# A change to a kernel

A Trainium2 kernel in raw Bass. Each change is traced through the code before it is run; then its result is given, and at the end why.

## The inputs

From the reference program:

~~~python
D_MODEL = 1024
BATCH = 1
SEQ = 512
DEPTH = 1
CHUNK = 64
Q_BLOCK = 128
CONV_DIM = D_MODEL // 2
CONV_WIDTH = 3
N_HEADS = 8
NOPE_DIM = 64
ROPE_DIM = 32
V_DIM = 64
Q_LORA = 384
KV_LORA = 256
ROPE_THETA = 10000.0
D_FF = 2816
PLE_DIM = 256
EPS = 1e-6
QK_DIM = NOPE_DIM + ROPE_DIM
SPLIT_SIZES = (CONV_DIM, CONV_DIM, CONV_DIM, Q_LORA, KV_LORA, ROPE_DIM, D_MODEL, D_MODEL)
N_IN = CONV_DIM * 3 + Q_LORA + KV_LORA + ROPE_DIM + 2 * D_MODEL
DEPTH_2 = 2
N_A_LAYERS = DEPTH_2 // 2
N_B_LAYERS = DEPTH_2 - N_A_LAYERS
MEM_LEN = 256
MEM_HEADS = 4
MEM_HEAD_DIM = 64
MEM_W = MEM_HEADS * MEM_HEAD_DIM
MIX_W = D_MODEL
MAIN_W = MIX_W - MEM_W
GLA_HEADS = 4
GLA_DV = MAIN_W // GLA_HEADS
GLA_DK = GLA_DV // 2
GLA_RANK = 16
GLA_GATE_NORM = 16.0
GLA_CHUNK = 16
NSA_HEADS = 12
NSA_GROUPS = 4
NSA_HEAD_DIM = MAIN_W // NSA_HEADS
NSA_REP = NSA_HEADS // NSA_GROUPS
CMP_BLOCK = 32
CMP_STRIDE = 16
CMP_HIDDEN = 128
SEL_BLOCK = 64
SEL_TOPK = 16
WINDOW = 512
Q_BLOCK_2 = 64
def setup_inputs(seed=0):
    out = dict(first_inputs(seed))
    for name, value in second_inputs(seed + 1).items():
        if name != "x":
            out[name + "_2"] = value
    return out
def setup_inputs(seed=0):
    import zlib
    import numpy as np
    out = dict(_drawn_inputs(seed))
    spreads = {}
    factors = {'g_q_lat': 8.0,
     'g_kv_lat': 7.558,
     'b_ffn_conv': 7.341,
     'mem_2': 2.972,
     'norm_mix_2': 8.0,
     'norm_mem_2': 8.0,
     'w_mem_kv_2': 2.954,
     'norm_ffn_2': 8.0,
     'conv_b_2': 8.0,
     'gla_w_gate_up_2': 4.158,
     'gla_b_gate_2': 37.217,
     'gla_out_norm_2': 8.0,
     'kv_norm_2': 24.841,
     'cmp_pos_2': 32.265,
     'cmp_b1_2': 176.815,
     'cmp_b2_2': 200.0,
     'rel_bias_2': 12.988,
     'final_norm_2': 22.89}
    for name, (base, spread) in spreads.items():
        noise = np.random.default_rng([zlib.crc32(name.encode()), seed]).standard_normal(out[name].shape)
        drawn = base * np.exp(spread * noise) if base else spread * noise
        out[name] = jnp.asarray(drawn.astype(out[name].dtype))
    for name, factor in factors.items():
        out[name] = (out[name] * factor).astype(out[name].dtype)
    return out
~~~

## The kernel

This version passes the check below. Parts that the changes do not touch are left out, as marked.

~~~python
from contextlib import ExitStack
import numpy as np
import concourse.bass as bass
from concourse import mybir
P = 128
S = 512
TT = S // P
D = 1024
KD = D // P
EPS = 1e-6
NEG = -1e30
CONV = 512
KC_ = CONV // P
# ... lines 14 to 21 left out
MEM = 256
MH, MDH = 4, 64
GH, GDK, GDV, GR = 4, 96, 192, 16
QUAD = 32
NH, NG, NDH = 12, 4, 64
# ... lines 27 to 31 left out
RING = 4
RAW = 2
UNIT = 1024
# ... lines 35 to 40 stand in the diff
WIDE = 3
TW = 640
# ... lines 43 to 53 left out
    units, at = [], UNIT
# ... lines 55 to 61 left out
def _cols(w, first, n=P):
# ... lines 63 to 71 left out
def weight_units(a):
# ... lines 73 to 93 left out
    at = 3 * CONV
# ... lines 95 to 98 left out
    turned = np.concatenate([r[:, h:], r[:, :h]], 1)
# ... lines 100 to 127 left out
    for first in range(2 * nk, 2 * nk + 2 * nv, 256):
# ... lines 129 to 152 left out
    at, where = 0, {}
# ... lines 154 to 162 left out
COL, N_COL = _column_layout()
# ... lines 164 to 168 left out
    def put(name, v, step=1, shift=0):
        m = np.asarray(v, np.float32).reshape(-1, P).T
        at = COL[name] + shift
        out[:, at:at + step * m.shape[1]:step] = m
# ... lines 173 to 194 left out
        at = COL[f"pos{i}"]
        out[:, at:at + LP] = a["cmp_pos_2"][i].reshape(LP, P).T
        at = COL[f"w2_{i}"]
# ... lines 198 to 269 left out
class Count:
    def __init__(self, eng):
        self.eng, self.n, self.loop = eng, {}, None
    def did(self, ins, sem, wait=True):
        ins.then_inc(sem, 1)
        self.n[sem] = self.n.get(sem, 0) + 1
        if wait:
            self.eng.wait_ge(sem, self.at(sem))
    def tell(self, sem):
        self.eng.sem_inc(sem, 1)
        self.n[sem] = self.n.get(sem, 0) + 1
    def at(self, sem):
        n = self.n.get(sem, 0)
# ... lines 283 to 288 left out
    def leave(self, turns):
        _, start, per = self.loop
        for sem, n in self.n.items():
            made = n - start.get(sem, 0)
            assert made == per.get(sem, 0), (sem.name, made)
            self.n[sem] = start.get(sem, 0) + turns * made
        self.loop = None
def build_program(nc, weights, x_t, p_t, mem_t, cols, rws, positions, rel, wgate, consts, chunk, buckets,
# ... lines 297 to 307 left out
    x_at = base[0]
# ... lines 309 to 314 left out
    u_at = base[0]
# ... lines 316 to 327 left out
    cosr, sinr = (nc.alloc_sbuf_tensor_at(name, [P, S], F32, offset=mkt_at + at) for name, at in (("cosr", 4096), ("sinr", 6144)))
    decay = fix("decay", [P, GH * TT])
    osum = fix("osum", [P, GH * TT])
    KB = 1024
    arena = -(-base[0] // KB) * KB
# ... lines 333 to 339 stand in the diff
    sg = put("sg", [P, 2 * KD, S], 0)
    lat = put("lat", [P, 5, S], 32 * KB)
# ... lines 342 to 351 left out
    pos_i = nc.alloc_sbuf_tensor_at("pos_i", [P, S], I32, offset=arena + 32 * KB)
    ang = put("ang", [P, 3, S], 34 * KB)
    relv = put("relv", [P, 16], 42 * KB)
    bk = put("bk", [P, TW], 42 * KB + 64)
# ... lines 356 to 361 stand in the diff
    y_d = nc.alloc_sbuf_tensor_at("y_d", [P, KD, S], F32, offset=x_at + 16 * KB)
    p_f = nc.alloc_sbuf_tensor_at("p_f", [P, 2, S], F32, offset=x_at)
    p_hi = nc.alloc_sbuf_tensor_at("p_hi", [P, 2, S], F32R, offset=x_at + 4 * KB)
    p_lo = nc.alloc_sbuf_tensor_at("p_lo", [P, 2, S], F32R, offset=x_at + 8 * KB)
# ... lines 366 to 395 left out
    pairs = put("pairs", [P, 3 * NH], 10 * KB)
# ... lines 397 to 399 left out
    kc = put("kc", [P, 2, 64], 52 * KB)
    gt = put("gt", [P, TT, 3 * NH], 52 * KB + 1280)
# ... lines 402 to 407 stand in the diff
    pt_c = [sq[:, 0, :], sq[:, 1, :], sqsum[:, :]]
    z = [put(f"z{j}", [P, NG, S], (12 + 8 * j) * KB) for j in range(2)]
# ... lines 410 to 412 left out
    acc = ctx.enter_context(nc.psum_tensor("acc", [P, 4, S], F32))
    sc = ctx.enter_context(nc.psum_tensor("sc", [P, 2, S], F32))
    pp = ctx.enter_context(nc.psum_tensor("pp", [P, 2, S], F32))
    ptp, pv = pp[:, 0, :], pp[:, 1, :]
    pvs = [ptp[:, :], pv[:, :]]
# ... lines 418 to 424 left out
    ident, ones = const[:, 0:P], const[:, P:2 * P]
# ... lines 426 to 437 left out
    sem = {n: ctx.enter_context(nc.semaphore(n)) for n in names}
# ... lines 439 to 442 left out
    def causal(heads, dest, **more):
        offs = [sum(range(i + 1)) * P for i in range(TT)]
        items = [[dict(q=[q(i)], k=k(slice(0, (i + 1) * P)), n=(i + 1) * P, bias=bias[:, S - (i + 1) * P:S],
                       off=offs[i]) for i in range(TT)] for q, k, bias, v in heads]
        turns = [[[dict(v=v(b), src=[offs[i] + b * P for i in range(b, TT)]) for b in together]
                  for together in ((0,), (2,), (1, 3))] for q, k, bias, v in heads]
        return dict(items=items, turns=turns, dest=dest, opens=True, closes=True, gate=None, compressed=None) | more
    def latent_couples():
        for pair in range(HA // 2):
# ... lines 452 to 454 left out
    def memory_couples(mq, layer):
        for pair in range(MH // 2):
            items, turns = [], []
            for e in range(2):
                p, hd = slice(e * MDH, (e + 1) * MDH), 2 * pair + e
                items.append([dict(q=[mq[p, pair, i * P:(i + 1) * P]], k=mkt[layer][p, pair, :], n=MEM,
                                   bias=zeros, off=MEM * i) for i in range(TT)])
                turns.append([[dict(v=mv[layer][:, b, hd * MDH:(hd + 1) * MDH],
                                    src=[MEM * i + b * P for i in range(TT)])] for b in range(MEM // P)])
            yield dict(items=items, turns=turns, dest=(xhi, xlo, 6 + pair), opens=True, closes=True, gate=None,
                       compressed=None)
    def branch_couples():
        def half(e):
            return slice(e * NDH, (e + 1) * NDH)
        for pair in range(NH // 2):
            t = pair // REP
            for b in range(2):
                heads = [(lambda i, e=e: qn[half(e), pair, i * P:(i + 1) * P],
                          lambda keys, e=e: kn[b][half(e), t, keys], toep[:, 2 * pair + e, :],
                          lambda kb, e=e: vn[b][:, kb, (2 * t + e) * NDH:(2 * t + e + 1) * NDH]) for e in range(2)]
# ... lines 475 to 485 stand in the diff
                c.update(item=n["item"], turn=n["turn"], pv=n["pv"], pair=n["pair"], copy={}, before=before)
                before = c
                n["item"] += 2 * rounds
                for k in range(len(c["turns"][0])):
                    for e in range(2):
                        who = "dve" if e and not aside(c, k) else "act"
# ... lines 492 to 518 stand in the diff
            return range(len(self.couples) + LAG)
        def stages(self, n):
            return self.couple(n), self.couple(n - LAG)
    def third(c):
        return c is not None and len(c["turns"][0]) == 3
    def place(c, k):
        sizes = [P * sum(len(x["src"]) for x in parts) for parts in c["turns"][0]]
# ... lines 526 to 536 stand in the diff
            return 0
        return max([before["pv"] + j + 1 for j in range(len(before["turns"][0]))
                    if place(before, j)[0] < a1 and a0 < place(before, j)[1]], default=0)
    def turned_of(c, j, e):
        before, x = c["held"], c["items"][e][j]
# ... lines 542 to 545 left out
    plan_a = Plan(latent_couples(), None)
    branches = list(branch_couples())
    plan_2 = Plan(branches[:2] + list(memory_couples(mq2, 1)) + branches[2:], plan_a)
    block = ctx.enter_context(nc.Block(no_gpsimd_drain=False))
    @block.sync
    def _(sp):
# ... lines 552 to 576 left out
    def _(pool):
        def split(unit, j, turn, used):
            pool.wait_ge(loaded[j], turn)
            if used is not None:
                pool.wait_ge(sem["w_used"], used)
# ... lines 582 to 615 left out
        def add_squares(made, first, last):
            for k in range(first, last):
# ... lines 618 to 621 left out
                else:
                    pool.wait_ge(sem["ss_added"], made + k)
                    ins = nc.gpsimd.tensor_tensor(sqsum[:, :], sqsum[:, :], of, ALU.add)
                ins.then_inc(sem["ss_added"], 1)
        def normalise(plan, s):
# ... lines 627 to 634 stand in the diff
        def compressed(j):
            pool.wait_ge(sem["cr_ready"], j + 1)
            p_ = s_c[:, j, :].rearrange("p (a b) -> p a b", b=32)
            r = cst[:, j, 2, :].unsqueeze(2).to_broadcast([P, 16, 32])
# ... lines 639 to 645 stand in the diff
        add_squares(SQ_UP0, KD // 2, KD)
# ... lines 647 to 656 left out
        for pair in range(2):
# ... lines 658 to 666 left out
        for j in range(3):
# ... lines 668 to 674 stand in the diff
            nc.gpsimd.tensor_tensor(h[:, k, :], h[:, k, :], tmp[:, :], ALU.mult).then_inc(sem["fin_done"], 1)
    @block.tensor
    def _(pe):
# ... lines 678 to 682 left out
        pairs_done = e_done = 0
        def bank(tile, n=S, p=P):
            return acc[0:p, tile % 4, 0:n]
# ... lines 686 to 689 left out
        def again(count):
            pe.wait_ge(sem["acc_free"], t - 2)
            for _ in range(count):
                nc.tensor.matmul(bank(t - 3), fhi[:, 0, 0:P], fhi[:, 1, :], start=True, stop=True)
        def open_tile(tile, turn=None):
            if turn is not None:
                pe.wait_ge(sem["acc_free"], turn)
            elif tile >= 4:
                pe.wait_ge(sem["acc_free"], tile - 3)
        def three(o, a_hi, a_lo, b_hi, b_lo, start, stop, begins=False, done=None):
# ... lines 700 to 706 left out
        def spread(x_hi, x_lo, arrivals=None, between=None, order=range(KD), begun=(), apart=0, after_values=None, early=None):
# ... lines 708 to 710 left out
            for turn, k in enumerate(order):
# ... lines 712 to 718 left out
                for at, m in products:
# ... lines 720 to 730 left out
                    slot, c = un % RING, piece % 8 * P
# ... lines 732 to 736 left out
        def stationary(x_hi, x_lo, kts, tiles, n=S, fresh=0, late=None, between=None, release=False):
            nonlocal t, un
            piece = 0
            for m in range(tiles):
                open_tile(t)
                for k in range(kts):
# ... lines 743 to 748 left out
                    slot, c = un % RING, piece % 8 * P
# ... lines 750 to 766 left out
        def led(x_hi, x_lo, kts, tiles):
            nonlocal t, un
            order = [(m, k) for k in range(kts) for m in range(WIDE)] + [(m, k) for m in range(WIDE, tiles) for k in range(kts)]
            for piece, (m, k) in enumerate(order):
# ... lines 771 to 776 left out
                slot, c = un % RING, piece % 8 * P
# ... lines 778 to 781 left out
        def stationary_loop(x_hi, x_lo, turns, groups=4, kts=KD, fresh=None):
# ... lines 783 to 825 left out
        def half_moving(half):
# ... lines 827 to 829 left out
            for k in range(KD):
                if k % 4 == 0:
                    pe.wait_ge(sem["w_split"], un + k // 4 + 1)
                slot, c = (un + k // 4) % RING, k % 4 * 256
# ... lines 834 to 862 left out
        def spread_roots(of, tiles=TT, o=pv, done="rs_ready"):
# ... lines 864 to 867 left out
        def memory(layer, sums, roots):
            nonlocal t, un, xs
            _, m_hi, m_lo = mem[layer]
            mark["mem", layer] = t
            for values in range(2):
                for k in range(KD):
# ... lines 874 to 881 left out
                    slot, c = un % RING, k % 4 * 2 * P
                    for i in range(2):
                        if k == 0:
                            open_tile(t + i)
                        done, begins = sem["acc_ready"] if k == KD - 1 else None, k % 4 == 0 and i == 0
# ... lines 887 to 909 left out
        def compressed_turn(j):
            pe.wait_ge(sem["cn_ready"], j + 1)
            if j == 2:
                pe.wait_ge(sem["pc_ready"], 1)
            for i in range(TT):
                part = slice(i * P, (i + 1) * P)
                m = nc.tensor.transpose(sc[:, j % 2, part], s_c[:, j, part], ident)
            m.then_inc(sem["ct_ready"], 1)
        def query_part(k):
            nonlocal un
            if k == 0:
                pe.wait_ge(sem["w_split"], un + 1)
                pe.wait_ge(sem["rs_taken"], bc)
                pe.wait_ge(sem["o_free"], pairs_done)
            slot, w = un % RING, slice(k * P, (k + 1) * P)
# ... lines 925 to 927 left out
        def branch_part(k):
            if k == 0:
                pe.wait_ge(sem["rs_taken"], bc)
            slot, c = (un - 1) % RING, (KC_ + k) * P
            three(pv[:, :], whi[:, slot, c:c + P], wlo[:, slot, c:c + P], yhi[:, k, :], ylo[:, k, :], k == 0, k == KC_ - 1,
                  done=sem["ya_ready"] if k == KC_ - 1 else None)
        def attention(plan, s, pts, between=None, meanwhile=None, first_turn=None):
            nonlocal pairs_done
            if e_done:
                pe.wait_ge(sem["g_ready"], e_done)
# ... lines 938 to 956 stand in the diff
            def turn(c, k):
                if aside(c, k) and c["pair"]:
                    pe.wait_ge(sem["o_free"], c["pair"])
                if aside(c, k) and c is plan.couples[0]:
                    first_turn()
# ... lines 962 to 977 stand in the diff
                for e in range(2):
                    who, count = c["copy"][k, e]
                    pe.wait_ge(sem[who + "_copied"], count)
# ... lines 981 to 990 stand in the diff
                        m = nc.tensor.matmul(o[e * 64:e * 64 + 64, S - size:S], c["turns"][e][k][part]["v"],
                                             pts[:, e, c0:c0 + size], start=c["opens"] and k == 0,
                                             stop=c["closes"] and last, skip_group_check=True)
                    c0 += size
                m.then_inc(sem["pv_done"], 1)
# ... lines 996 to 1014 stand in the diff
        def feed_forward(squared):
# ... lines 1016 to 1055 left out
        stationary(lathi[:, 3:5, :], latlo[:, 3:5, :], 2, 4)
        stationary(yhi, ylo, KC_, KD - 1)
# ... lines 1058 to 1064 stand in the diff
        xs += HA // 2
        stationary(xhi, xlo, KD, KD, fresh=KD, between={(3, 0): lambda: sum_features(KD, MEM // P),
                                                        (3, 3): lambda: spread_roots(rstd_mt, MEM // P)})
# ... lines 1068 to 1081 left out
        def low_rank():
            pe.wait_ge(sem["wn_ready"], 1)
            narrow(sc[:, 0, :], wn, QUAD, sem["lr_raw"])
# ... lines 1085 to 1186 left out
            pe.wait_ge(sem["acc_free"], mark["filled", 6])
# ... lines 1188 to 1196 left out
        for pair in range(2):
# ... lines 1198 to 1211 left out
        for turn in range(len(G_ROUNDS)):
# ... lines 1213 to 1232 left out
                    pe.wait_ge(sem["acc_free"], mark["placed", hd])
# ... lines 1234 to 1287 left out
        narrow(bank(t), wn2, P // 2, sem["acc_ready"])
# ... lines 1289 to 1313 left out
        compressed_turn(0)
        stationary(xhi, xlo, KD, 1)
        compressed_scores(2)
# ... lines 1317 to 1323 stand in the diff
        spread(xhi, xlo, {k: xs + i + 1 for i, k in enumerate(MEM_SECOND)}, order=MEM_SECOND)
        xs += (NH + MH) // 2
# ... lines 1326 to 1334 left out
    def _(dve):
# ... lines 1336 to 1341 left out
        V = nc.vector
        def take(p=P, cols_=S):
            i = t if n.loop is None else n.loop[0] * n.loop[2][sem["acc_free"]] + t
            dve.wait_ge(sem["acc_ready"], i + 1)
            return acc[0:p, t % 4, 0:cols_]
        def give(ins):
            nonlocal t
            n.did(ins, sem["acc_free"])
            t += 1
        def did(ins):
            n.did(ins, sem["dve_step"])
# ... lines 1353 to 1360 left out
        def add_square(first, cols_=S, of=None):
# ... lines 1362 to 1371 left out
        def invert(of=root_t):
# ... lines 1373 to 1446 left out
        def feed_forward(which):
            roots(rstd)
            did(V.memset(u[:, :, 0:2], 0.0))
            per = {sem["acc_free"]: 4, sem["u_ready"]: 4, sem["dve_step"]: 4, sem["c_ready"]: 4,
                   sem["fm_ready"]: 2, sem["x_ready"]: 2}
            c0 = COL[which]
# ... lines 1453 to 1484 left out
        def softmaxes(plan, s, pts, between=None, first=None):
            def scored(at, j):
                if between and at * TT + j in between:
                    between[at * TT + j]()
# ... lines 1489 to 1499 stand in the diff
                n.did(V.reciprocal(stat[:, c["slot"], 2, 2 * j:2 * j + 2], stat[:, c["slot"], 1, 2 * j:2 * j + 2]),
                      sem["r_ready"], False)
            def copied(c, k):
                if c["copy"][k, 1][0] != "dve":
                    return
                dve.wait_ge(sem["t_ready"], c["turn"] + 2 * k + 2)
# ... lines 1506 to 1512 stand in the diff
                dve.wait_ge(sem["pv_done"], c["pv"] + len(c["turns"][0]))
                hi, lo, tile = c["dest"]
                of = pvs[c["pair"] % 2]
                did(V.tensor_copy(hi[:, tile, :], of))
# ... lines 1517 to 1547 stand in the diff
            dve.wait_ge(sem["mm_ready"], KD * layer + k + 1)
            n.did(V.tensor_tensor(mem[layer][2][:, k, :], ebank[k % 2][:, 0:MEM], plain(mem[layer][1][:, k, :]),
# ... lines 1550 to 1553 left out
        def memory_told(layer):
            dve.wait_ge(sem["mv_ready"], 2 * layer + 2)
            for i in range(2):
                n.tell(sem["acc_free"])
# ... lines 1558 to 1562 left out
        add_square(False, of=ebank[2:])
# ... lines 1564 to 1569 left out
        def angles():
# ... lines 1571 to 1578 left out
            c1 = 6.28125
# ... lines 1580 to 1651 left out
        n.did(V.tensor_tensor(sq[:, 0, :], sq[:, 0, :], tmp[:, :], ALU.add), sem["rot_ready"], False)
        n.did(V.tensor_tensor(sq[:, 1, :], sq[:, 1, :], rstd2[:, :], ALU.subtract), sem["rot_ready"], False)
        for i in range(HA // 2):
            dve.wait_ge(sem["q_copied"], i + 1)
            n.tell(sem["acc_free"])
# ... lines 1657 to 1659 left out
        for i in range(0, 4, 2):
# ... lines 1661 to 1664 left out
            n.tell(sem["acc_free"])
# ... lines 1666 to 1670 left out
        def last_branch():
            dve.wait_ge(sem["sig_ready"], KD)
# ... lines 1673 to 1679 stand in the diff
            give(V.tensor_tensor(xlo[:, i, :], acc[:, (t0 + i) % 4, :], plain(xhi[:, i, :]), ALU.subtract))
            n.tell(sem["x_ready"])
        for i in range(KD):
            a = acc[:, (t0 + i) % 4, :]
# ... lines 1684 to 1686 left out
            n.did(V.tensor_tensor(a, a, sg[:, i, :], ALU.add), sem["mix_ready"])
# ... lines 1688 to 1704 left out
        def embedded(first, last):
            for k in range(first, last):
                dve.wait_ge(sem["e_copied"], k + 1)
                n.tell(sem["acc_free"])
# ... lines 1709 to 1719 left out
        add_square(False, of=sqbanks)
# ... lines 1721 to 1728 left out
        def queries(i):
            a, own, third = take(), slice(0, GDK), slice(i * QUAD, (i + 1) * QUAD)
# ... lines 1731 to 1734 left out
        def keys(i):
            a, own, third = take(), slice(0, GDK), slice(i * QUAD, (i + 1) * QUAD)
# ... lines 1737 to 1794 left out
        for pair in range(2):
# ... lines 1796 to 1801 left out
        for pair in range(2):
# ... lines 1803 to 1856 left out
        for turn in range(len(G_ROUNDS)):
# ... lines 1858 to 1929 left out
        n.n[sem["acc_free"]] += TT
# ... lines 1931 to 1941 left out
        def last_query():
            dve.wait_ge(sem["mq_ready"], 1)
            n.did(memory_query(1, pv), sem["qkv_ready"], False)
        def compressed_scored(j):
# ... lines 1946 to 1961 left out
            p_, low = of.rearrange("p (a b) -> p a b", b=32), cst[:, j, 0, :]
            did(V.tensor_reduce(low, p_, AX, ALU.min))
            n.did(V.tensor_tensor(p_, p_, low.unsqueeze(2).to_broadcast([P, 16, 32]), ALU.subtract), sem["cs_scored"], False)
        def compressed_inverted(j):
            dve.wait_ge(sem["cp_ready"], j + 1)
            did(V.tensor_reduce(cst[:, j, 1, :], s_c[:, j, :].rearrange("p (a b) -> p a b", b=32), AX, ALU.add))
            did(V.reciprocal(cst[:, j, 2, :], cst[:, j, 1, :]))
            r = cst[:, j, 2, :].rearrange("p (t h) -> p t h", t=TT)
            n.did(V.tensor_tensor(r, r, gt[:, :, 4 * j:4 * j + 4], ALU.mult), sem["cr_ready"], False)
# ... lines 1971 to 1990 left out
        for pair in range(NH // 2):
# ... lines 1992 to 2008 left out
        compressed_inverted(1)
        queries(WIDE + 2, WIDE + 3)
# ... lines 2011 to 2017 stand in the diff
            residual(k)
# ... lines 2019 to 2026 left out
    def _(act):
# ... lines 2028 to 2032 left out
        A = nc.scalar
        def load(to, what, name):
            act.dma_start(to, what).then_inc(sem[name], 16)
        def did(ins):
            n.did(ins, sem["act_step"])
        def warm(func):
            did(A.activation(spare[:, :], C("eps"), func))
        def square(what, to=None):
# ... lines 2041 to 2046 left out
        freed = 0
        def ahead(gain, first, last, released=True):
            nonlocal freed
            for k in range(first, last):
                if released and k < KD - 1:
                    freed += 1
                    act.wait_ge(sem["x_free"], freed)
# ... lines 2054 to 2059 left out
        def highs(gain, then_square=True, after={}):
            nonlocal src
            for k in range(KD):
# ... lines 2063 to 2065 left out
                n.did(A.activation(h[:, k, :], of, ACT.Copy), sem["act_step"], False)
# ... lines 2067 to 2076 left out
        def memory_ahead(layer, k):
# ... lines 2078 to 2080 left out
            n.did(A.activation(ebank[k % 2][:, 0:MEM], raw, ACT.Identity, scale=gain), sem["act_step"], False)
# ... lines 2082 to 2088 left out
        def squares(tiles, to=None):
# ... lines 2090 to 2094 left out
        def root(count, to=root_t):
            nonlocal bc
            act.wait_ge(sem["bc_ready"], bc + 1)
            n.did(A.activation(to[:, :], pv[:, 0:to.shape[-1]], ACT.Sqrt, scale=1.0 / count, bias=C("eps")), sem["rt_ready"])
            bc += 1
        def feed_forward(which, func):
            nonlocal fed
            c0 = COL[which]
            warm(func)
            per = {sem["a_ready"]: 4, sem["v_ready"]: 2, sem["fh_ready"]: 2}
            with act.Fori(0, KF_ // 2) as i:
                n.enter(i, per)
                for pair in range(2):
# ... lines 2108 to 2116 left out
                    n.did(A.activation(fhi[:, bass.ds(i * 2 + pair, 1), :].rearrange("p a n -> p (a n)"), fprod,
                                       ACT.Copy), sem["fh_ready"])
            n.leave(KF_ // 2)
            fed += KF_ // 2
        def softmaxes(plan, s, pts, between=None):
            def raised(at, j):
                if between and at * TT + j + 1 in between:
                    between[at * TT + j + 1]()
                c = plan.couple(at)
# ... lines 2126 to 2132 stand in the diff
            def copied(c, k):
                c0, c1 = place(c, k)
                if aside(c, k):
                    act.wait_ge(sem["t_ready"], c["turn"] + 2 * k + 2)
                    if readers(c, k):
                        act.wait_ge(sem["pv_done"], readers(c, k))
# ... lines 2139 to 2167 stand in the diff
        soon = WIDE * P
        load(wraw[:, 0, 0:soon], weights[0, :, 0:soon], "in_first_w")
# ... lines 2170 to 2179 left out
        for i in range(KC_):
# ... lines 2181 to 2183 left out
            n.did(A.activation(yhi[:, i, :], conv[i % 2], ACT.Copy), sem["yh_ready"])
# ... lines 2185 to 2194 left out
        for i in range(HR):
            part = slice(i * ROPE, (i + 1) * ROPE)
            n.did(A.activation(cosr[part, :], cs[NOPE:QK, :], ACT.Copy), sem["act_step"], False)
            n.did(A.activation(sinr[part, :], cs[QK:P, :], ACT.Copy), sem["act_step"], False)
# ... lines 2199 to 2227 left out
        def write_distances():
            act.wait_ge(sem["vr_ready"], 1)
# ... lines 2230 to 2236 stand in the diff
            act.wait_ge(sem["mix_ready"], i + 1)
            n.did(A.activation(xhi[:, i, :], acc[:, (mark["mix"] + i) % 4, :], ACT.Copy), sem["mh_ready"])
# ... lines 2239 to 2256 left out
        def embedded(first, last):
            for k in range(first, last):
                tile = mark["down0"] + k
                act.wait_ge(sem["acc_ready"], tile + 1)
                n.did(A.activation(e[:, k, :], acc[:, tile % 4, :], ACT.Copy), sem["e_copied"], False)
# ... lines 2262 to 2273 left out
        for k in range(KD + 1):
            if k < KD:
                tile = mark["ple"] + k
                act.wait_ge(sem["acc_ready"], tile + 1)
                n.did(A.activation(acc[:, tile % 4, :], acc[:, tile % 4, :], ACT.Sigmoid), sem["ple_sig"], False)
# ... lines 2279 to 2297 left out
        def memory_raised(pair):
            for half in range(2):
                for e in range(2):
                    act.wait_ge(sem["ml_ready"], 4 * pair + 2 * half + e + 1)
                    for i in (2 * half, 2 * half + 1):
                        p_, at = s_m[pair][:, e, i, :], slice(TT * e + i, TT * e + i + 1)
# ... lines 2304 to 2317 left out
        def raised(turn):
            for b in range(2):
                e_ = epair[turn % 2][0:GDK, b, :]
                act.wait_ge(sem["e_ready"], 2 * turn + b + 1)
                n.did(A.activation(e_, e_, ACT.Exp), sem["f_ready"], False)
        for pair in range(2):
            memory_raised(pair)
        for pair in range(2):
            memory_copied(pair)
        for turn in range(len(G_ROUNDS)):
# ... lines 2328 to 2342 left out
        for i in range(TT):
            if i + 1 < TT:
                og_squares(i + 1)
            for first, last in ((0, 4), (4, 6)):
                tile = mark["og"] + 2 * i + first // 4
                act.wait_ge(sem["acc_ready"], tile + 1)
                n.did(A.activation(xhi[:, first:last, i * P:(i + 1) * P],
                                   acc[:, tile % 4, 0:(last - first) * P].rearrange("p (c n) -> p c n", n=P),
                                   ACT.Copy), sem["hi_ready"], False)
# ... lines 2352 to 2376 left out
        for i in range(TT):
            tile = mark["vs"] + i
            act.wait_ge(sem["acc_ready"], tile + 1)
            for j in range(2):
# ... lines 2381 to 2384 left out
                else:
                    n.did(ins, sem["acc_free"], False)
# ... lines 2387 to 2397 left out
        def compressed_copied(j):
            act.wait_ge(sem["ct_ready"], j + 1)
            n.did(A.activation(pt_c[j], sc[:, j % 2, :], ACT.Copy), sem["pc_ready"], False)
        warm(ACT.Exp)
        compressed_raised(0)
        compressed_raised(1)
# ... lines 2404 to 2410 stand in the diff
        def final_gain(k):
            act.wait_ge(sem["sq_ready"], n.at(sem["sq_ready"]))
# ... lines 2413 to 2421 left out
        n.did(A.activation(tmp[:, :], ptp, ACT.Copy), sem["fin_ready"], False)
# ... lines 2423 to 2429 left out
def kernel(**inputs):
# ... lines 2431 to 2451 left out
    args = [nc.dram_tensor(f"in_{k}", v.shape, mybir.dt.from_np(v.dtype), kind="ExternalInput").ap()
            for k, v in arrays.items()]
    args.append(nc.dram_tensor("out_t", (P, KD, S), F32, kind="ExternalOutput").ap())
# ... lines 2455 to 2458 left out
~~~

## The check

Each version is built for the chip and then run in the instruction-level simulator with its race detector on. The run must end, and the outputs must be finite and agree with the reference within bounds. A version can fail by a data race, a semaphore race, a deadlock, NaN or inf, wrong values, a read of memory that it has not written, or a refusal by the build. The simulator fills memory that was never written with NaN and refuses most reads of bytes that still belong to an earlier tile. The race detector takes semaphore waits and drains, with what follows from them, as order. Queue order serves between TensorE's matmuls and transposes, except in the row-tile case below; on another engine it does not order a compute instruction's write after an earlier compute instruction's read, whatever the distance. It also counts as data races, when nothing orders them, two engines on one PSUM bank and 32-partition quadrant, reads included; two matmuls from different row tiles of one tiling mode into one bank and quadrant; and two Pool instructions in which different Q7 cores both read or both write the same 16 partitions, the cores being counted from each operand's start partition. A wait on an engine's compute instruction covers its earlier compute instructions. Most reads of SBUF or PSUM bytes last written under another tensor's name are refused, padding included.

## Change 1, to the kernel above

~~~diff
--- before.py
+++ after.py
@@ -35,6 +35,8 @@
 LEVELS = 7
 SW = (1 + 2 + 3 + 4) * P
 LAG = 2
+SLOTS = 3
+SC = 2
 N_IDLE = 12, 2, 2
 N_AGAIN = 3, 2
 C_TURN = 5
@@ -333,7 +335,7 @@
     def put(name, shape, at, dt=F32):
         assert arena + at + int(np.prod(shape[1:])) * 4 <= 229344, (name, arena, at)
         return nc.alloc_sbuf_tensor_at(name, shape, dt, offset=arena + at)
-    stat = put("stat", [P, 2, 3, 8], 90 * KB + 512)
+    stat = put("stat", [P, SLOTS, 3, 8], 90 * KB + 512)
     oroot = put("oroot", [P, GH * TT], 90 * KB + 704)
     fhi = put("fhi", [P, KF_, S], 0, F32R)
     flo = put("flo", [P, KF_, S], 44 * KB, F32R)
@@ -356,6 +358,7 @@
     vr = nc.alloc_sbuf_tensor_at("vr", [P, TW], F32, offset=mkt_at)
     s_a = put("s_a", [P, 4, SW], 32 * KB)
     pt_a = put("pt_a", [P, 2, SW], 52 * KB)
+    s_a2 = nc.alloc_sbuf_tensor_at("s_a2", [P, 2, SW], F32, offset=u_at)
     qf = nc.alloc_sbuf_tensor_at("qf", [P, HA, S], F32, offset=x_at)
     kf = nc.alloc_sbuf_tensor_at("kf", [P, HA, S], F32, offset=x_at + 16 * KB)
     y_o = put("y_o", [P, KD, S], 32 * KB)
@@ -402,6 +405,9 @@
     mq2 = put("mq2", [P, 2, S], 86 * KB + 512)
     s_2 = put("s_2", [P, 4, SW], 54 * KB)
     pt_2 = put("pt_2", [P, 2, SW], 74 * KB)
+    s_2hi = nc.alloc_sbuf_tensor_at("s_2hi", [P, 2, S], F32, offset=x_at + 8 * KB)
+    s_2lo = nc.alloc_sbuf_tensor_at("s_2lo", [P, 2, S], F32, offset=x_at + 24 * KB)
+    s_2in = put("s_2in", [P, 2, S // 2], 84 * KB)
     cst = put("cst", [P, 3, 3, 16], 52 * KB + 512)
     s_c = put("s_c", [P, 3, S], 74 * KB)
     vcw = nc.alloc_sbuf_tensor_at("vcw", [P, NH // 2, P], F32, offset=u_at)
@@ -475,11 +481,26 @@
                 yield causal(heads, (xhi, xlo, pair), opens=b == 0, closes=b == 1,
                              gate=lambda i, e, b=b, pair=pair: gt[:, i, NH * (b + 1) + 2 * pair + e:NH * (b + 1) + 2 * pair + e + 1],
                              compressed=pair if b else None)
+    def weights_a(c, e, j):
+        x = c["items"][e][j]
+        of = s_a2[:, e, :] if c["slot"] == 2 else s_a[:, 2 * c["slot"] + e, :]
+        return of[:, x["off"]:x["off"] + x["n"]]
+    def weights_2(c, e, j):
+        x = c["items"][e][j]
+        if c["slot"] < 2:
+            return s_2[:, 2 * c["slot"] + e, x["off"]:x["off"] + x["n"]]
+        if not third(c):
+            return (s_2lo, s_2hi)[j // 2][:, e, j % 2 * MEM:j % 2 * MEM + MEM]
+        return (s_2lo[:, e, 3 * P:4 * P], s_2in[:, e, :], s_2lo[:, e, 0:3 * P], s_2hi[:, e, :])[j]
+    def block_of(c, e, a, of):
+        j = max(j for j, x in enumerate(c["items"][e]) if x["off"] <= a)
+        a -= c["items"][e][j]["off"]
+        return of(c, e, j)[:, a:a + P]
     class Plan:
         def __init__(self, couples, before):
             n = dict(before.n) if before else dict(item=0, turn=0, act=0, dve=0, pv=0, pair=0, couple=0)
-            self.first, self.areas, self.last = dict(n), 0, {}
-            self.couples, before, latest, held = list(couples), None, None, [None, None]
+            self.first = dict(n)
+            self.couples, before, latest, held = list(couples), None, None, [None] * SLOTS
             for c in self.couples:
                 rounds = len(c["items"][0])
                 assert rounds == TT
@@ -492,27 +513,47 @@
                         n[who] += not (e and aside(c, k))
                         c["copy"][k, e] = who, n[who]
                         n["turn"] += 1
-                c["slot"] = n["couple"] % 2
+                c["slot"] = (n["couple"] - self.first["couple"]) % SLOTS
                 c["held"], held[c["slot"]] = held[c["slot"]], c
-                c["areas"], used = [], S
-                for x in c["items"][0]:
-                    if used + x["n"] > S:
-                        self.areas, used = self.areas + 1, 0
-                    c["areas"].append((self.areas - 1, used))
-                    used += x["n"]
-                    self.last[self.areas - 1] = c["item"] + 2 * len(c["areas"]) - 2
                 c["latest"], latest = latest, c
                 n["couple"] += 1
                 n["pv"] += len(c["turns"][0])
                 n["pair"] += c["closes"]
             self.n = n
+            pairs, last = [0, 1], {}
+            def fill(user):
+                pairs.append(pairs.pop(0))
+                before, last[pairs[-1]] = last.get(pairs[-1]), user
+                return pairs[-1], before
+            for at in self.steps():
+                if at == LAG:
+                    pairs.insert(0, SC)
+                c, b = self.stages(at)
+                if c:
+                    c["scores"], used = [], S
+                    for j, x in enumerate(c["items"][0]):
+                        if at < LAG or used + x["n"] > S:
+                            used, filled = 0, dict(couple=c, item=0)
+                            pair, before = fill(filled)
+                        filled["item"] = c["item"] + 2 * j
+                        c["scores"].append((pair, used, before if used == 0 else None, filled))
+                        used += x["n"]
+                if b:
+                    b["into"] = [None if aside(b, k) else fill(dict(couple=b, turn=k)) for k in range(len(b["turns"][0]))]
         def opened(self, tiles):
             self.shift = tiles % 4
-        def bank(self, c, j, e):
-            return (2 * c["areas"][j][0] + e + self.shift) % 4
-        def words(self, c, j):
-            at = c["areas"][j][1]
-            return slice(at, at + c["items"][0][j]["n"])
+        def bank(self, pair, e):
+            return (2 * pair + e + self.shift) % 4
+        def area(self, pair, e):
+            return sc[:, e, :] if pair == SC else acc[:, self.bank(pair, e), :]
+        def scored(self, c, j, e):
+            pair, at, _, _ = c["scores"][j]
+            return self.area(pair, e)[:, at:at + c["items"][0][j]["n"]]
+        def turned(self, c, k, e):
+            c0, c1 = place(c, k)
+            if aside(c, k):
+                return pvs[(c["pair"] + 1) % 2][:, e * (S // 2):e * (S // 2) + c1 - c0]
+            return self.area(c["into"][k][0], e)[:, 0:c1 - c0]
         def couple(self, n):
             return self.couples[n] if 0 <= n < len(self.couples) else None
         def steps(self):
@@ -526,11 +567,6 @@
         return sum(sizes[:k]), sum(sizes[:k + 1])
     def aside(c, k):
         return third(c) and k == 1
-    def turned(c, k, e):
-        c0, c1 = place(c, k)
-        if aside(c, k):
-            return pvs[(c["pair"] + 1) % 2][:, e * (S // 2):e * (S // 2) + c1 - c0]
-        return sc[:, e, 0:c1 - c0]
     def readers(c, k):
         before, (a0, a1) = c["latest"], place(c, k)
         if before is None:
@@ -627,8 +663,7 @@
             for c, j in [(c, j) for c in plan.couples for j in range(TT)]:
                 pool.wait_ge(sem["r_ready"], (c["item"] + 2 * j) // 2 + 1)
                 for e in range(2):
-                    x = c["items"][e][j]
-                    p_ = s[:, 2 * c["slot"] + e, x["off"]:x["off"] + x["n"]]
+                    p_ = s(c, e, j)
                     r = stat[:, c["slot"], 2, 2 * j + e:2 * j + e + 1]
                     nc.gpsimd.tensor_scalar(p_, p_, r, c["gate"](j, e) if c["gate"] else 1.0, ALU.mult,
                                             ALU.mult).then_inc(sem["pn_ready"], 1)
@@ -639,7 +674,7 @@
             nc.gpsimd.tensor_tensor(p_, p_, r, ALU.mult).then_inc(sem["cn_ready"], 1)
         split_first()
         splits(RAW, U_LATENT + RING - 1)
-        normalise(plan_a, s_a)
+        normalise(plan_a, weights_a)
         splits(U_LATENT + RING - 1, U_UP0 + WIDE)
         add_squares(SQ_UP0, 0, KD // 2)
         splits(U_UP0 + WIDE, U_UP0 + WIDE + 1)
@@ -668,7 +703,7 @@
             compressed(j)
             if j < 2:
                 splits(U_BRANCH + j, U_BRANCH + j + 1)
-        normalise(plan_2, s_2)
+        normalise(plan_2, weights_2)
         splits(U_BRANCH + 2, N_UNITS)
         pool.wait_ge(sem["fin_ready"], POOLED + 1)
         for k in range(KD - POOLED, KD):
@@ -938,19 +973,25 @@
             pe.wait_ge(sem["rs_taken"], bc)
             opened = t
             plan.opened(opened)
+            def freed(before, e):
+                if "turn" in before:
+                    who, count = before["couple"]["copy"][before["turn"], e]
+                    pe.wait_ge(sem[who + "_copied"], count)
+                else:
+                    pe.wait_ge(sem["s_ready"], before["item"] + e + 1)
             def scores(n, j):
                 c, g = plan.couple(n), n * TT + j
                 if between and g in between:
                     between[g]()
-                area, begins = c["areas"][j]
-                for e in range(2 if begins == 0 else 0):
-                    if area < 2:
-                        pe.wait_ge(sem["acc_free"], opened - (opened - 1 - plan.bank(c, j, e)) % 4)
-                    else:
-                        pe.wait_ge(sem["s_ready"], plan.last[area - 2] + e + 1)
+                pair, column, before, _ = c["scores"][j]
+                for e in range(2):
+                    if before:
+                        freed(before, e)
+                    elif column == 0 and pair != SC:
+                        pe.wait_ge(sem["acc_free"], opened - (opened - 1 - plan.bank(pair, e)) % 4)
                 for e in range(2):
                     x = c["items"][e][j]
-                    nc.tensor.matmul(acc[:, plan.bank(c, j, e), plan.words(c, j)], x["q"][0], x["k"], start=True,
+                    nc.tensor.matmul(plan.scored(c, j, e), x["q"][0], x["k"], start=True,
                                      stop=True).then_inc(sem["sc_ready"], 1)
                 if meanwhile and g in meanwhile:
                     meanwhile[g]()
@@ -962,16 +1003,16 @@
                 for e in range(2):
                     items, blocks = c["items"][e], [a for x in c["turns"][e][k] for a in x["src"]]
                     pe.wait_ge(sem["pn_ready"], c["item"] + 2 * (len(items) - 1) + e + 1)
-                    if k and not aside(c, k):
-                        who, count = c["copy"][0, e]
-                        pe.wait_ge(sem[who + "_copied"], count)
-                    elif c["before"] and not k:
-                        before = c["before"]
-                        who, count = before["copy"][len(before["turns"][0]) - 1, e]
-                        pe.wait_ge(sem[who + "_copied"], count)
+                    if not aside(c, k) and c["into"][k][1]:
+                        freed(c["into"][k][1], e)
                     for b, a in enumerate(blocks):
-                        m = nc.tensor.transpose(turned(c, k, e)[:, b * P:(b + 1) * P], s[:, 2 * c["slot"] + e, a:a + P], ident)
+                        m = nc.tensor.transpose(plan.turned(c, k, e)[:, b * P:(b + 1) * P], block_of(c, e, a, s), ident)
                     m.then_inc(sem["t_ready"], 1)
+            def added(c):
+                pair = c["compressed"]
+                pe.wait_ge(sem["pc_ready"], pair // 2 + 1)
+                nc.tensor.matmul(pvs[pairs_done % 2], vcw[:, pair, :], pt_c[pair // 2], start=False, stop=False,
+                                 skip_group_check=True)
             def values(c, k):
                 nonlocal pairs_done
                 last = k == len(c["turns"][0]) - 1
@@ -981,10 +1022,6 @@
                 if c["opens"] and k == 0 and pairs_done >= 2:
                     pe.wait_ge(sem["o_free"], pairs_done - 1)
                 o, (c0, _) = pvs[pairs_done % 2], place(c, k)
-                if last and c["compressed"] is not None:
-                    pair = c["compressed"]
-                    pe.wait_ge(sem["pc_ready"], pair // 2 + 1)
-                    nc.tensor.matmul(o, vcw[:, pair, :], pt_c[pair // 2], start=False, stop=False, skip_group_check=True)
                 for part in range(len(c["turns"][0][k])):
                     size = P * len(c["turns"][0][k][part]["src"])
                     for e in range(2):
@@ -996,19 +1033,16 @@
                 pairs_done += last and c["closes"]
             for n in plan.steps():
                 c, b = plan.stages(n)
-                last = len(b["turns"][0]) - 1 if b else 0
-                for k in range(last):
-                    turn(b, k)
                 if c:
-                    scores(n, 0)
-                    scores(n, 1)
+                    for j in range(TT):
+                        scores(n, j)
                 if b:
-                    turn(b, last)
-                    for k in range(last + 1):
+                    for k in range(len(b["turns"][0])):
+                        turn(b, k)
+                    if b["compressed"] is not None:
+                        added(b)
+                    for k in range(len(b["turns"][0])):
                         values(b, k)
-                if c:
-                    scores(n, 2)
-                    scores(n, 3)
             pe.wait_ge(sem["s_ready"], plan.n["item"])
             pe.wait_ge(sem["act_copied"], plan.n["act"])
             pe.wait_ge(sem["dve_copied"], plan.n["dve"])
@@ -1058,7 +1092,7 @@
         pe.wait_ge(sem["qkv_ready"], 2)
         pe.wait_ge(sem["rot_placed"], 16 * 2 * HA)
         assert un == U_LATENT
-        attention(plan_a, s_a, pt_a, None,
+        attention(plan_a, weights_a, pt_a, None,
                   {g: lambda g=g: branch_part(g) for g in range(KC_)}, lambda: pe.wait_ge(sem["ya_taken"], 1))
         mark["mix"] = t
         led(yhi, ylo, KC_, KD)
@@ -1317,7 +1351,7 @@
         compressed_turn(1)
         assert un == U_BRANCH - 1
         meanwhile = {g: lambda g=g: query_part(g) for g in range(KD)}
-        attention(plan_2, s_2, pt_2, {C_TURN: lambda: compressed_turn(2), LAG * TT - 1: lambda: pe.wait_ge(sem["pc_ready"], 3),
+        attention(plan_2, weights_2, pt_2, {C_TURN: lambda: compressed_turn(2), LAG * TT - 1: lambda: pe.wait_ge(sem["pc_ready"], 3),
                                       2 * TT: lambda: pe.wait_ge(sem["qkv_ready"], 3)}, meanwhile,
                   lambda: pe.wait_ge(sem["qkv_ready"], 4))
         assert un == U_BRANCH
@@ -1489,11 +1523,11 @@
                 c = plan.couple(at)
                 for e in range(2):
                     x, item = c["items"][e][j], c["item"] + 2 * j + e
-                    dve.wait_ge(sem["sc_ready"], plan.last[c["areas"][j][0]] + e + 1)
+                    dve.wait_ge(sem["sc_ready"], c["scores"][j][3]["item"] + e + 1)
                     if turned_of(c, j, e):
                         dve.wait_ge(sem["t_ready"], turned_of(c, j, e))
-                    n.did(V.tensor_tensor_reduce(s[:, 2 * c["slot"] + e, x["off"]:x["off"] + x["n"]],
-                                                 acc[:, plan.bank(c, j, e), plan.words(c, j)], x["bias"], 1.0, 3e38, ALU.add, ALU.min,
+                    n.did(V.tensor_tensor_reduce(s(c, e, j),
+                                                 plan.scored(c, j, e), x["bias"], 1.0, 3e38, ALU.add, ALU.min,
                                                  stat[:, c["slot"], 0, 2 * j + e:2 * j + e + 1]), sem["s_ready"], False)
             def inverted(c, j):
                 dve.wait_ge(sem["p_ready"], c["item"] + 2 * j + 2)
@@ -1506,7 +1540,7 @@
                 c0, c1 = place(c, k)
                 if readers(c, k):
                     dve.wait_ge(sem["pv_done"], readers(c, k))
-                n.did(V.tensor_copy(pts[:, 1, c0:c1], turned(c, k, 1)), sem["dve_copied"], False)
+                n.did(V.tensor_copy(pts[:, 1, c0:c1], plan.turned(c, k, 1)), sem["dve_copied"], False)
             def output(c):
                 if not c["closes"]:
                     return
@@ -1517,31 +1551,27 @@
                 n.did(V.tensor_tensor(lo[:, tile, :], of, plain(hi[:, tile, :]), ALU.subtract),
                       sem["x_ready"])
                 n.tell(sem["o_free"])
-            for at in plan.steps():
+            for at in (*plan.steps(), len(plan.couples) + LAG):
                 c, b = plan.stages(at)
-                latest = plan.couple(at - 1)
+                latest, summed = plan.couple(at - 1), plan.couple(at - LAG - 1)
+                if summed:
+                    output(summed)
                 if at == LAG and first is not None:
                     first()
-                if latest:
-                    scored(at - 1, 2)
-                if b:
-                    copied(b, 0)
-                if latest:
-                    scored(at - 1, 3)
-                    inverted(latest, 2)
-                if b:
-                    copied(b, len(b["turns"][0]) - 1)
                 if c:
                     scored(at, 0)
+                    scored(at, 1)
                 if latest:
                     inverted(latest, 3)
                 if c:
-                    scored(at, 1)
-                if b:
-                    output(b)
+                    scored(at, 2)
+                for k in range(len(b["turns"][0]) if b else 0):
+                    copied(b, k)
                 if c:
                     inverted(c, 0)
                     inverted(c, 1)
+                    scored(at, 3)
+                    inverted(c, 2)
         def memory_low(layer, k):
             if k == 0:
                 mark["memory x", layer] = n.at(sem["x_ready"])
@@ -1673,7 +1703,7 @@
             dve.wait_ge(sem["ya_ready"], 1)
             n.did(V.tensor_tensor(sg[:, KD - 1, :], sg[:, KD - 1, :], pv, ALU.mult), sem["ya_taken"], False)
         dve.wait_ge(sem["in_chunk"], 16)
-        softmaxes(plan_a, s_a, pt_a, {KC_ + 1: last_branch})
+        softmaxes(plan_a, weights_a, pt_a, {KC_ + 1: last_branch})
         t0 = t
         def mixed_low(i):
             dve.wait_ge(sem["mh_ready"], i + 1)
@@ -2011,7 +2041,7 @@
         give(memory_query(0, take()))
         n.tell(sem["qkv_ready"])
         compressed_scored(2)
-        softmaxes(plan_2, s_2, pt_2, {2: lambda: compressed_inverted(2)}, last_query)
+        softmaxes(plan_2, weights_2, pt_2, {2: lambda: compressed_inverted(2)}, last_query)
         entry("nffn2")
         feed_forward("ffn2")
         for k in range(KD):
@@ -2126,7 +2156,7 @@
                 for e in range(2):
                     x, item = c["items"][e][j], c["item"] + 2 * j + e
                     act.wait_ge(sem["s_ready"], item + 1)
-                    p_ = s[:, 2 * c["slot"] + e, x["off"]:x["off"] + x["n"]]
+                    p_ = s(c, e, j)
                     st_ = stat[:, c["slot"], :, 2 * j + e:2 * j + e + 1]
                     n.did(A.activation(p_, p_, ACT.Exp, scale=-1.0, bias=st_[:, 0, :], accum_out=st_[:, 1, :]),
                           sem["p_ready"], False)
@@ -2139,29 +2169,23 @@
                     both = pvs[(c["pair"] + 1) % 2].rearrange("p (e n) -> p e n", e=2)
                     n.did(A.activation(pts[:, :, c0:c1], both, ACT.Copy), sem["act_copied"], False)
                     return
-                for e in range(2):
-                    if c["copy"][k, e][0] != "act":
-                        continue
-                    act.wait_ge(sem["t_ready"], c["turn"] + 2 * k + e + 1)
-                    if readers(c, k):
-                        act.wait_ge(sem["pv_done"], readers(c, k))
-                    n.did(A.activation(pts[:, e, c0:c1], turned(c, k, e), ACT.Copy), sem["act_copied"], False)
+                if c["copy"][k, 0][0] != "act":
+                    return
+                act.wait_ge(sem["t_ready"], c["turn"] + 2 * k + 1)
+                if readers(c, k):
+                    act.wait_ge(sem["pv_done"], readers(c, k))
+                n.did(A.activation(pts[:, 0, c0:c1], plan.turned(c, k, 0), ACT.Copy), sem["act_copied"], False)
             warm(ACT.Exp)
             for at in plan.steps():
                 c, b = plan.stages(at)
-                latest = plan.couple(at - 1)
-                if b:
-                    copied(b, 0)
-                if latest:
-                    raised(at - 1, 2)
-                if b:
-                    for k in range(1, len(b["turns"][0])):
-                        copied(b, k)
-                if latest:
-                    raised(at - 1, 3)
                 if c:
                     raised(at, 0)
                     raised(at, 1)
+                for k in range(len(b["turns"][0]) if b else 0):
+                    copied(b, k)
+                if c:
+                    raised(at, 2)
+                    raised(at, 3)
         def tiles(x, count=KD):
             return [x[:, k, :] for k in range(count)]
         load(col[:, 0:N_SOON], cols[:, 0:N_SOON], "in_soon")
@@ -2230,7 +2254,7 @@
             act.wait_ge(sem["w_split"], U_LATENT + RING - 1)
             act.dma_start(distances.rearrange("h (r n) -> h r n", n=TW),
                           vr[0:NH, :].unsqueeze(1).to_broadcast([NH, P, TW])).then_inc(sem["dist_out"], 16)
-        softmaxes(plan_a, s_a, pt_a, {TT: write_distances})
+        softmaxes(plan_a, weights_a, pt_a, {TT: write_distances})
         act.wait_ge(sem["pv_done"], plan_a.n["pv"])
         load(mem[0][0][:, :, :], mem_t, "in_mem0")
         for i in range(KD):
@@ -2404,7 +2428,7 @@
         for j in range(2):
             compressed_copied(j)
         compressed_raised(2)
-        softmaxes(plan_2, s_2, pt_2, {C_TURN + 1: lambda: compressed_copied(2)})
+        softmaxes(plan_2, weights_2, pt_2, {C_TURN + 1: lambda: compressed_copied(2)})
         entry("nffn2")
         feed_forward("ffn2", ACT.Silu)
         warm(ACT.Sqrt)
~~~

### Trace

1. The hunks in order.
- Constants: `SLOTS = 3` weight slots, and `SC = 2` names the `sc` banks as a third bank pair.
- `stat` grows from 2 to 3 slots.
- New `s_a2` at `u_at`; new `s_2hi`, `s_2lo` inside the x area; new `s_2in` at 84 KB.
- `weights_a`, `weights_2`, `block_of` map (couple, head, block) to SBUF.
- `Plan` deals pairs 0, 1 (acc) and SC by `fill`, for scores and for turns.
- `turned` becomes a method; Pool `normalise` takes the mapping.
- PE: `freed` waits, all four scores first, then turns, `added`, values.
- DVE and ACT: loops reordered, and `output` moves one step later.
- Calls pass `weights_a` or `weights_2`.

2. `stat`: 3*3*8*4 = 288 bytes, so 90 KB+512 to 90 KB+800. `oroot` starts at 90 KB+704 and takes 64 bytes. Does slot 2 (704 to 800) collide with it? Yes in bytes. The name and the `og_squares` code place `oroot` in the GLA stage between the two plans. In plan_2 every slot-2 row is rewritten as `stat` before it is read: row 0 by the DVE accumulator, row 1 by `accum_out=st_[:, 1, :]`, row 2 by `V.reciprocal`. The lifetimes look apart, though the lines using `oroot` are left out.

3. Space: the new top is 92160+800 = 92960. The assert allows arena <= 136384. The old top 92928 allowed 136416. `arena` is a multiple of 1024, so both admit at most 133 KB = 136192, ending at 229152 <= 229344. It builds.

4. `s_2in`: 2*256*4 = 2 KB, 84 to 86 KB. `pt_2` is 74 KB+10240 = 84 KB; `mq2` starts at 86 KB+512. It fits the gap between the printed tensors. `s_a2` takes 2*1280*4 = 10240 bytes at `u_at`; u's size and neighbours are left out. `u` has a visible write in `feed_forward`, and `vcw` is read only in plan_2. No printed line shows a live tenant there during plan_a.

5. `s_2hi` and `s_2lo` are 4 KB each at x_at+8 KB and x_at+24 KB. With 2 KB tiles and 16 KB halves these are tiles 4 and 5 of xhi and xlo. Who still reads those? `query_part(g)` for g = 0 to 7, on PE. plan_2 has couples 0 to 13: pair 0 (two branches), two memory couples, then pairs 1 to 5. Slot 2 holds couples 2, 5, 8, 11. DVE first writes there at couple 2, after `dve.wait_ge(sem["sc_ready"], ...)` of g >= 8, which comes after g = 7 on PE. Closed.

6. Do outputs overwrite live weights? Tile 4 belongs to branch pair 4, closed by couple 11, itself in slot 2. `output` waits `pv_done` of couple 11, whose values follow its transposes. Tile 5 comes from couple 13. No later couple uses slot 2, and both tiles are rewritten whole under xhi/xlo before `spread`. Memory outputs go to tiles 6 and 7. Closed.

7. Slot-2 layout: a causal couple uses `s_2lo[384:512]`, `s_2in`, `s_2lo[0:384]`, `s_2hi`, with widths 128, 256, 384, 512 and no overlap. Memory uses four 256-wide quarters. `turned_of` is partly left out and works from `held`. If it compares flat offsets, couple 5 block 0 (flat 0:128) matches memory turn 0, while its bytes were read by memory turn 1. Is that a race? Couple 5's scores are issued in PE step 5, after couple 2's turns in step 4, so the `sc_ready` wait covers both turns. Those turns waited `pn_ready`, so Pool and ACT are covered too, `stat` included. Closed without `turned_of`.

8. Bank dealing. In steps 0 and 1 each score takes 0, 1, 0, 1. First uses wait `acc_free`; later ones wait `s_ready`. At step 2 of plan_a: items 0,1 to SC; item 2 to 0 (after couple 1 item 2); item 3 to 1. Turn 0 of couple 0 goes to SC (after couple 2 item 1), turn 2 to 0 (after couple 2 item 2). Step 3: items 0,1 to pair 1, item 2 to SC after turn 0, item 3 to 0 after turn 2.

9. SC's first use waits for nothing. Is an older reader of `sc` possible? PE has by then waited for `s_ready` of couple 0 item 3, which DVE makes after `inverted(c, 1)` and so after ACT's `p_ready`. Earlier DVE and ACT reads are covered. In plan_2, g = 7 also waits `pc_ready` 3, after `compressed_turn(2)` wrote `sc`.

10. Deadlock: DVE runs `scored` 0, 1, then 2, then `copied(b, ...)`, and only later `scored(at, 3)`. Does a turn ever wait on item 3? Causal scores take X, Y, Z and turns X, Y: items 1 and 2, both scored before `copied`. Memory scores take X (0,1), Y (2,3) and turns Z, X: again item 1. In plan_2 step 2 this is SC, 0, then 1, SC. Item 3's pair is awaited by the next step's scores, or in step 14 by the first turn, by which time DVE has finished `scored(13, 3)`. No cycle.

11. ACT raises 0 and 1, copies, then raises 2 and 3. DVE's `inverted(c, 0)` and `(c, 1)` need the first two; `inverted(c, 2)` comes last and needs ACT's third, which stands behind the copies and itself waits for `s_ready` only. `inverted(latest, 3)` in the next step needs ACT's last of the previous one. Pool's `r_ready` counts stay in order 0, 1, 2, 3 per couple. The couple transposed in step n has its item 3 inverted in step n-1. Closed.

12. `output` now opens DVE step n for couple n-3, needing `pv_done` from PE step n-1. An aside turn for couple n-2 waits `o_free` = `c["pair"]`, supplied by that same opening or an earlier one. The extra iteration `len(plan.couples) + LAG` emits the last output; every other `couple` there is None. Closed.

13. `added` moves before values. It uses `start=False` on `pvs[pairs_done % 2]`; compressed couples have b = 1, so the pair was opened by couple b = 0, whose first turn covers 512 columns on both 64-partition halves with start. The Trainium skill's PSUM page says a matmul without `first_mm` adds where the bit is set, so the sum keeps its terms. `pc_ready` 3 was reached at g = 7.

14. PSUM collisions: the PSUM page names any two engines on one bank and quadrant. ACT copies bank e = 0 of a turn and DVE bank e = 1; an aside turn lies in one `pvs` bank, and ACT alone copies it. DVE waits for the last score of a fill through `c["scores"][j][3]["item"]`, so PE is not still writing columns beside a read. Refill waits on the last reader per e. Closed.

15. Callbacks: plan_2's DVE key 2 (`compressed_inverted(2)`) runs before `scored(0, 2)`, feeding Pool, then `compressed_turn(2)` at g = 5, then ACT key 6 at `raised(1, 1)`, then PE at g = 7. `last_query` at DVE step 2 follows g = 7 and precedes the aside turn's `qkv_ready` 4. plan_a's `last_branch` at key 5 follows `branch_part(3)` at g = 3. None loops back.

16. Weighing: no fault follows from the printed lines. The riskiest new access is slot 2 placed in xhi/xlo tiles 4 and 5, closed by the `sc_ready` wait in `scored` and the `pv_done` wait in `output`. What remains open is the left-out layout behind `u_at` and the lines that use `oroot`. The forecast is a pass.

Verdict before the run: it passes the check (chance of passing: 77 in 100).

### Result

The version passed the check. It also gave the right result on a Trainium2 chip.

## Why change 1 passed

A near version read memory that it had not written, or went out of bounds:

~~~text
RuntimeError: Attempt to read data for sbuf tensor xlo_54 (id: 11) accessed memory that's potentially conflicting with
  - s_2lo_155 (line 409, 
~~~

From that version to this one:

~~~diff
--- before.py
+++ after.py
@@ -514,5 +514,5 @@
                         c["copy"][k, e] = who, n[who]
                         n["turn"] += 1
-                c["slot"] = n["couple"] % SLOTS
+                c["slot"] = (n["couple"] - self.first["couple"]) % SLOTS
                 c["held"], held[c["slot"]] = held[c["slot"]], c
                 c["latest"], latest = latest, c
~~~

Slot 2 of plan_2 is held in `s_2hi` and `s_2lo`, which lie over tiles 4 and 5 of xhi and xlo. `query_part` still reads all eight tiles under their old names through g = 7.

`c["slot"] = (n["couple"] - self.first["couple"]) % SLOTS` restarts the slots in each plan, so couples 2, 5, 8 and 11 use slot 2. Couple 2's first score is g = 8. DVE waits on it through `sc_ready`, after query_part(7) on the in-order TensorE. No couple after 11 uses these bytes, so the outputs of tiles 4 and 5 stand.

The near version counts on from plan_a. With four couples there (`HA` is left out; `N_HEADS = 8`), slot 2 takes couples 1, 4, 7, 10 and 13. Couple 1 is scored at g = 4 to 7, and its item 0 is written to `s_2lo[:, e, 384:512]`, in tiles 4 and 5, as soon as its own score is done. query_part(4) or query_part(5) then likely read xlo bytes last written as `s_2lo`. That matches the message's pair of names; the instruction is cut off. Couple 13's weights would also meet tile 4's `output` in step 14 (not run). The deciding rule is the check's: most reads of bytes last written under another tensor's name are refused, and the read of `xlo` in the message was one.

The trace in hindsight. The forecast was right. Step 5 decided it: slot 2 on couples 2, 5, 8 and 11, and a first write at g >= 8, after query_part(7). Step 6 closed the other end, the outputs to tiles 4 and 5. One claim in step 10 is false: step 14 is not the only step where a turn awaits item 3's pair. In plan_2 step 2, turn 0 of couple 0 takes pair 1 and so waits for couple 1's item 3, and with four couples in plan_a the first turn of its step 4 waits for couple 3's item 3. DVE scores both items in the step before, so step 10's conclusion of no cycle stands. Step 5 used the right slots but did not quote the `self.first["couple"]` line that makes them so, and that line alone separates the near version.

Steps 2 and 4 rested on left-out lines (uses of `oroot`, the layout behind `u_at`). Step 5 also took the reads in `query_part` and the xhi/xlo layout from left-out lines. The pass, also on the chip, settles the `oroot` and `u_at` doubts for this version.

To carry over. When a rotating slot is placed over bytes that an earlier stage still reads, list by number which couples use that slot, counting from the plan's own start, and check the first against the last old read and the last against the first new write.
